# A change to a kernel

A Trainium2 kernel in Tile for eight cores. Each change is traced through the code before it is run; then its result is given, and at the end why.

## The inputs

From the reference program:

~~~python
D_MODEL = 1024
BATCH = 1
SEQ = 1024
DEPTH = 1
N_MEM = 256
ML_HEADS = 4
ML_DIM = 1024
ML_HEAD_DIM = ML_DIM // ML_HEADS
ML_CHUNK = 128
HG_EXPAND = 128
HG_DIM = 1024
HG_HEADS = HG_DIM // HG_EXPAND
HG_VDIM = HG_DIM // HG_HEADS
HG_CHUNK = 64
X_HEADS = 4
X_HEAD_DIM = D_MODEL // X_HEADS
D_FF = 2816
CONV_W = 3
EPS = 1e-6
IN_SPLITS = (2 * ML_DIM, ML_DIM, ML_DIM, 4 * ML_HEADS,
             HG_DIM, HG_DIM, HG_DIM, HG_DIM, HG_DIM,
             D_MODEL, D_MODEL)
IN_DIM = 4 * ML_DIM + 4 * ML_HEADS + 5 * HG_DIM + 2 * D_MODEL
kernel_name = "hybrid_mlstm_hgrn2_gated_merge_encoder"
_drawn_inputs = setup_float32
def setup_float32(seed: int = 0) -> dict:
    key = jax.random.key(0)
    ks = jax.random.split(key, 26)
    f32 = jnp.float32
    def nrm(k, shape, scale):
        return jax.random.normal(k, shape, f32) * scale
    def gain(k, shape):
        return 1.0 + 0.02 * jax.random.normal(k, shape, f32)
    fbias_mask = jnp.array([0.0, 1.0, 0.0, 1.0], f32)[:, None]
    ml_gate_b = (fbias_mask * jnp.linspace(3.0, 6.0, ML_HEADS, dtype=f32)[None, :])[None] \
        + nrm(ks[6], (DEPTH, 4, ML_HEADS), 0.1)
    return {
        "x": nrm(ks[0], (BATCH, SEQ, D_MODEL), 1.0),
        "mem": nrm(ks[1], (BATCH, N_MEM, D_MODEL), 1.0),
        "norm_mix_g": gain(ks[2], (DEPTH, D_MODEL)),
        "w_in": nrm(ks[3], (DEPTH, D_MODEL, IN_DIM), D_MODEL ** -0.5),
        "ml_conv_w": nrm(ks[4], (DEPTH, CONV_W, 2 * ML_DIM), CONV_W ** -0.5),
        "ml_conv_b": nrm(ks[5], (DEPTH, 2 * ML_DIM), 0.02),
        "ml_gate_b": ml_gate_b,
        "ml_norm_g": gain(ks[7], (DEPTH, ML_DIM)),
        "hg_lb": nrm(ks[8], (2, DEPTH + 1, HG_DIM), 0.1),
        "hg_norm_g": gain(ks[9], (DEPTH, HG_DIM)),
        "w_branch_m": nrm(ks[10], (DEPTH, ML_DIM, D_MODEL), ML_DIM ** -0.5),
        "w_branch_h": nrm(ks[11], (DEPTH, HG_DIM, D_MODEL), HG_DIM ** -0.5),
        "w_out": nrm(ks[12], (DEPTH, D_MODEL, D_MODEL), D_MODEL ** -0.5),
        "norm_x_g": gain(ks[13], (DEPTH, D_MODEL)),
        "norm_mem_g": gain(ks[14], (DEPTH, D_MODEL)),
        "w_q_x": nrm(ks[15], (DEPTH, D_MODEL, D_MODEL), D_MODEL ** -0.5),
        "w_kv_x": nrm(ks[16], (DEPTH, D_MODEL, 2 * D_MODEL), D_MODEL ** -0.5),
        "w_o_x": nrm(ks[17], (DEPTH, D_MODEL, D_MODEL), D_MODEL ** -0.5),
        "norm_ffn_g": gain(ks[18], (DEPTH, D_MODEL)),
        "w_up": nrm(ks[19], (DEPTH, D_MODEL, 2 * D_FF), D_MODEL ** -0.5),
        "ffn_conv_w": nrm(ks[20], (DEPTH, CONV_W, D_FF), CONV_W ** -0.5),
        "ffn_conv_b": nrm(ks[21], (DEPTH, D_FF), 0.02),
        "w_down": nrm(ks[22], (DEPTH, D_FF, D_MODEL), D_FF ** -0.5),
        "norm_final_g": gain(ks[23], (D_MODEL,)),
    }
def setup_float32(seed=0):
    import zlib
    import numpy as np
    out = dict(_drawn_inputs(seed))
    spreads = {}
    factors = {'norm_mix_g': 3.933,
     'ml_conv_b': 64.0,
     'ml_norm_g': 21.671,
     'hg_lb': 8.0,
     'hg_norm_g': 8.0,
     'norm_x_g': 8.0,
     'norm_mem_g': 8.0,
     'norm_ffn_g': 14.424,
     'ffn_conv_b': 19.316,
     'norm_final_g': 8.441}
    for name, (base, spread) in spreads.items():
        noise = np.random.default_rng([zlib.crc32(name.encode()), seed]).standard_normal(out[name].shape)
        drawn = base * np.exp(spread * noise) if base else spread * noise
        out[name] = __import__('jax').numpy.asarray(drawn.astype(out[name].dtype))
    for name, factor in factors.items():
        out[name] = (out[name] * factor).astype(out[name].dtype)
    return out
def setup_inputs():
    return {k: jnp.asarray(v).astype(jnp.bfloat16) for k, v in setup_float32(0).items()}
~~~

## The kernel

This version passes the check below. Parts that the changes do not touch are left out, as marked.

~~~python
from concourse import mybir
import concourse.bass as bass
from concourse.masks import make_identity
from concourse.replica_groups import get_cc_xor_peer_info
F = mybir.dt.float32
B = mybir.dt.bfloat16
H = mybir.dt.float16
I32 = mybir.dt.int32
A = mybir.AluOpType
AF = mybir.ActivationFunctionType
AX = mybir.AxisListType
ALL8 = ("core_a", "core_b", "hbm")
GRP = [list(range(8))]
EPS = 1e-6
NEG = -1.0e30
def input_shard_spec():
    return {
        "ml_norm_g": (None, ("core_a", "core_b")),
        "hg_norm_g": (None, ALL8),
        "hg_lb": (None, None, ALL8),
    }
class K:
    pass
def rsqrt_pool(g, out, v):
    g.nc.gpsimd.tensor_tensor(out, v, g.mhalf[:, 0 : out.shape[1]], A.pow)
def setup_consts(g):
    nc, cp = g.nc, g.cp
    g.idb = cp.tile([128, 128], B, name="idb")
    make_identity(nc, g.idb[:])
    g.idh = cp.tile([128, 128], H, name="idh")
    make_identity(nc, g.idh[:])
    g.idf = cp.tile([128, 128], F, name="idf")
    make_identity(nc, g.idf[:])
    g.mhalf = cp.tile([128, 16], F, name="mhalf")
    nc.vector.memset(g.mhalf[:], -0.5)
    g.onesf = cp.tile([128, 128], F, name="onesf")
    nc.vector.memset(g.onesf[:], 1.0)
    g.onesh = cp.tile([128, 128], H, name="onesh")
    nc.vector.memset(g.onesh[:], 1.0)
    g.onesb = cp.tile([128, 1], B, name="onesb")
    nc.vector.memset(g.onesb[:], 1.0)
    g.le = cp.tile([128, 128], F, name="le")
    g.ge = cp.tile([128, 128], F, name="ge")
    nc.gpsimd.affine_select(out=g.le[:], in_=g.onesf[:], pattern=[[1, 128]], compare_op=A.is_ge, fill=0.0, base=0, channel_multiplier=-1)
    nc.gpsimd.affine_select(out=g.ge[:], in_=g.onesf[:], pattern=[[-1, 128]], compare_op=A.is_ge, fill=0.0, base=0, channel_multiplier=1)
    g.zrow = cp.tile([128, 1], F, name="zrow")
    nc.vector.memset(g.zrow[:], 0.0)
    off = g.vpar * 64
    g.sel = cp.tile([40, 8], F, name="sel")
# ... lines 50 to 52 left out
    g.esel = cp.tile([128, 64], F, name="esel")
    nc.vector.tensor_copy(g.esel[:], g.idf[:, bass.ds(off, 64)])
    g.mown = []
    for d, m in ((0, g.le), (1, g.ge)):
        t = cp.tile([128, 64], F, name=f"mown{d}")
        nc.vector.tensor_scalar(t[:], m[:, bass.ds(off, 64)], -NEG, NEG, A.mult, A.add)
        g.mown.append(t)
def load_params(g, part):
    nc, cp, ins = g.nc, g.cp, g.ins
    v = lambda n: ins[n].rearrange("a (r c) -> (a r) c", c=128)
    if part == 0:
        rowa = cp.tile([8, 128], B, name="rowa")
# ... lines 65 to 67 left out
        t = cp.tile([128, 8], F, name="gmix")
# ... lines 69 to 71 left out
    if part == 1:
        g.rows = rows = cp.tile([78, 128], B, name="rows")
# ... lines 74 to 78 left out
        g.gb = cp.tile([128, 16], B, name="gb")
        nc.sync.dma_start(out=g.gb[:], in_=ins["ml_gate_b"].rearrange("a g h -> a (g h)").to_broadcast([128, 16]))
        g.hgn = cp.tile([128, 128], B, name="hgn")
        nc.sync.dma_start(out=g.hgn[:], in_=ins["hg_norm_g"][:, :].to_broadcast([128, 128]))
        return
    g.frow = cp.tile([104, 128], B, name="frow")
# ... lines 85 to 88 left out
def make_params(g, part):
# ... lines 90 to 94 left out
    p = cp.tile([128, n], F, name=f"prm{part}")
# ... lines 96 to 101 left out
    g.lb = cp.tile([128, 2], F, name="lb")
    dlt = cp.tile([128, 2], F, name="dlt")
# ... lines 104 to 106 left out
    g.olb = cp.tile([128, 2], F, name="olb")
    nc.vector.tensor_scalar(g.olb[:], g.lb[:], -1.0, 1.0, A.mult, A.add)
    g.nolb = cp.tile([128, 2], F, name="nolb")
    nc.vector.tensor_scalar(g.nolb[:], g.lb[:], 1.0, -1.0, A.mult, A.add)
    g.cw = cp.tile([128, 2, 4, 2], F, name="cw")
    g.mln = cp.tile([128, 2], F, name="mln")
    cw = p[:, 6:70].rearrange("p (j i r) -> p i j r", i=2, r=8)
    for r, (tile_i, half) in enumerate(((g.vpid, g.vpar), (g.vhd * 2 + (1 - g.vpar), 1 - g.vpar))):
        nc.vector.tensor_copy(g.cw[:, :, :, r : r + 1], cw[:, :, :, bass.ds(tile_i, 1)])
        nc.vector.tensor_copy(g.mln[:, r : r + 1], p[:, 4:6][:, bass.ds(half, 1)])
    g.ng["mem"] = p[:, 70:78]
def norm_stats(g, tiles, pool, jt=("t2k", 2)):
    nc = g.nc
    n = len(tiles)
    ss = pool.tile([128, n], F, tag="nss", bufs=4, name="nss")
    rs = pool.tile([128, n], F, tag="nrs", bufs=4, name="nrs")
    for i, t in enumerate(tiles):
        jk = pool.tile([128, 1024], B, tag=jt[0], bufs=jt[1], name=jt[0])
# ... lines 125 to 131 left out
def norm_scale(g, tiles, rs, pool, xt=("xh", 8)):
    nc = g.nc
    xn = []
    for i, t in enumerate(tiles):
        xh = pool.tile([128, 1024], H, tag=xt[0], bufs=xt[1], name=xt[0])
        nc.vector.tensor_scalar(xh[:], t, rs[:, i : i + 1], None, A.mult)
        xn.append(xh)
    return xn
def norm_cols(g, xn, dst, gain, ptag="ps"):
# ... lines 141 to 143 left out
    for k0 in range(0, 8, kk):
        pt = ps_tile(g, ptag)
        pb = pt[:].bitcast(H).rearrange("p (k t) -> p k t", k=kk)
        for k in range(k0, k0 + kk):
            for i, t in enumerate(xn):
                nc.tensor.transpose(pb[:, k - k0, i * 128 : (i + 1) * 128], t[:, k * 128 : (k + 1) * 128], g.idh[:])
        for k in range(k0, k0 + kk):
            if k % 2 == 0:
                nc.vector.tensor_scalar(dst(k), pb[:, k - k0], gain[:, k : k + 1], None, A.mult)
            else:
                nc.scalar.activation(dst(k), pb[:, k - k0], AF.Copy, scale=gain[:, k : k + 1])
def ps_tile(g, tag="ps"):
    return g.pp.tile([128, 512], F, tag=tag, bufs=g.psb[tag], name=tag)
def proj_T(g, w, c0, rhs_of, n, tag="ps"):
    pt = ps_tile(g, tag)
    for k in range(8):
        g.nc.tensor.matmul(pt[:, 0:n], w[:, k, c0 : c0 + 128], rhs_of(k), start=k == 0, stop=k == 7)
    return pt
def kernel(tc, ins, outs):
    nc = tc.nc
    g = K()
    g.nc, g.tc, g.ins, g.outs = nc, tc, ins, outs
    g.spid = nc.sync.partition_id()
    g.vpid = nc.vector.partition_id()
    g.apid = nc.scalar.partition_id()
    g.shd = g.spid // 2
    g.vhd = g.vpid // 2
    g.vpar = g.vpid % 2
    g.tpar = nc.tensor.partition_id() % 2
    with tc.sbuf_pool(name="cp", bufs=1) as cp, tc.sbuf_pool(name="wp", bufs=2) as wp:
        g.cp, g.wp = cp, wp
        g.kvr = cp.tile([128, 8, 512], H, name="kvr")
        g.rg = cp.tile([128, 8, 256], H, name="rg")
        g.rym = cp.tile([128, 8, 128], H, name="rym")
        g.gate = cp.tile([1, 1, 1], F, name="gate")
        g.ryh = cp.tile([128, 8, 128], H, name="ryh")
        g.W = {}
        g.w2cm = None
        g.w4cm = tc.sbuf_pool(name="w4p", bufs=4, side="right", reuse_waits="tile")
        g.w4p = g.w4cm.__enter__()
        phase1(g)
        phase2(g)
        g.w2cm.__exit__(None, None, None)
        g.e_cm.__exit__(None, None, None)
        g.w4cm.__exit__(None, None, None)
def phase1(g):
    nc, tc, ins = g.nc, g.tc, g.ins
    with tc.psum_pool(name="pp1", bufs=6) as pp, tc.sbuf_pool(name="p1", bufs=1) as p1:
        g.pp, g.p1 = pp, p1
        g.psb = {"ps": 3, "h": 2, "g": 1}
        z_cm = tc.sbuf_pool(name="zp", bufs=1, side="right")
        zp = z_cm.__enter__()
        g.zp = zp
        x_cm = tc.sbuf_pool(name="xp", bufs=1)
        xp = x_cm.__enter__()
        g.xp = xp
        xt = []
        for i in range(4):
            t = xp.tile([128, 2, 1024], B, tag="xt", bufs=4, name="xt")
            nc.sync.dma_start(out=t[:], in_=ins["x"][0, i * 256 : (i + 1) * 256, :].rearrange("(b p) c -> p b c", p=128))
            xt += [t[:, 0], t[:, 1]]
        setup_consts(g)
        load_params(g, 0)
        win = ins["w_in"][0].rearrange("(k p) c -> p k c", p=128)
        c128 = g.spid * 128
        def wload(src, tag, bufs, w, pool=zp):
            t = pool.tile([128, 8, w], B, tag=tag, bufs=bufs, name=tag)
            o = 0
            for s, n in src:
                nc.sync.dma_start(out=t[:, :, o : o + n], in_=s)
                o += n
            return t
        wff = wload([(win[:, :, bass.ds(c128 + 5136, 128)], 128)], "w2", 2, 128, xp)
        wfb = wload([(win[:, :, bass.ds(c128 + 6160, 128)], 128)], "w2", 2, 128, xp)
        wg = wload([(win[:, :, 4096:4112], 16)], "wg", 1, 16)
        whq = wload([(win[:, :, bass.ds(c128 + 4112, 128)], 128)], "w4", 4, 128, g.w4p)
        load_params(g, 1)
        wig = wload([(win[:, :, bass.ds(c128 + 7184, 128)], 128), (win[:, :, bass.ds(c128 + 8208, 128)], 128)], "w4", 4, 256, g.w4p)
        oth = (g.shd * 2 + (1 - g.spid % 2)) * 128
        wk = wload([(win[:, :, bass.ds(c128 + 1024, 128)], 128), (win[:, :, bass.ds(c128 + 2048, 128)], 128)], "w4", 4, 256, g.w4p)
        wq = wload([(win[:, :, bass.ds(c128, 128)], 128), (win[:, :, bass.ds(oth, 128)], 128)], "w4", 4, 256, g.w4p)
        wgt = wload([(win[:, :, bass.ds(c128 + 9232, 128)], 128), (win[:, :, bass.ds(c128 + 10256, 128)], 128)], "w4", 4, 256, g.w4p)
        wo = wload([(win[:, :, bass.ds(c128 + 3072, 128)], 128), (win[:, :, bass.ds(oth + 3072, 128)], 128)], "w4", 4, 256, g.w4p)
        wkvs = ins["w_kv_x"][0].rearrange("(k p) c -> p k c", p=128)
        wkv = wload([(wkvs[:, :, bass.ds(c128, 128)], 128), (wkvs[:, :, bass.ds(c128 + 1024, 128)], 128)], "w4", 4, 256, g.w4p)
        load_params(g, 2)
        for n in ("w_branch_m", "w_branch_h"):
            load_w(g, n, g.wp)
        t_cm = tc.sbuf_pool(name="tp", bufs=1, side="right")
        tp = t_cm.__enter__()
        g.tp = tp
        z = zp.tile([128, 8, 1096], H, name="z")
        nc.gpsimd.memset(z[:, :, 0:1], 0.0)
        nc.gpsimd.memset(z[:, :, 1025:1096], 0.0)
        sig = [xp.tile([128, 1024], F, tag="xt", bufs=4, name="xt") for _ in range(2)]
        for hh in range(2):
            tiles = xt[hh * 4 : hh * 4 + 4]
            norm_cols(g, norm_scale(g, tiles, norm_stats(g, tiles, xp), xp), lambda k: z[:, k, 1 + hh * 512 : 513 + hh * 512], g.ng["mix"])
            for s, w in zip(sig, (wff, wfb)):
                pt = proj_T(g, w, 0, lambda k: z[:, k, 1 + hh * 512 : 513 + hh * 512], 512)
                nc.scalar.activation(s[:, hh * 512 : hh * 512 + 512], pt[:], AF.Sigmoid)
        make_params(g, 1)
        off = g.tpar * 64
        zq = [z[:, k, bass.ds(off, 1024)].rearrange("p (s t) -> p s t", t=128) for k in range(8)]
        gp = ps_tile(g)
        for b in range(8):
            for k in range(8):
                nc.tensor.matmul(gp[:, b * 16 : b * 16 + 16], z[:, k, 1 + b * 128 : 129 + b * 128], wg[:, k, :], start=k == 0, stop=k == 7)
        g4 = p1.tile([128, 8, 4], F, name="g4")
        gpv = gp[:, 0:128].rearrange("p (b q h) -> p b q h", b=8, q=4)
        gbv = g.gb[:].rearrange("p (q h) -> p q h", q=4)
        nc.vector.tensor_tensor(g4[:], gpv[:, :, :, bass.ds(g.vhd, 1)].rearrange("p b q h -> p b (q h)"), gbv[:, :, bass.ds(g.vhd, 1)].rearrange("p q h -> p (q h)").unsqueeze(1).to_broadcast([128, 8, 4]), A.add)
        xg = g4[:].rearrange("p b (d q) -> p q d b", q=2)
        ax = p1.tile([128, 2, 8], F, name="ax")
        nc.vector.scalar_tensor_tensor(ax[:], xg[:, 1], -1.0, xg[:, 1], A.mult, A.max)
        sg = p1.tile([128, 2, 8], F, name="sg")
        nc.scalar.activation(sg[:], ax[:], AF.Sigmoid)
        lsg = p1.tile([128, 2, 8], F, name="lsg")
        nc.scalar.activation(lsg[:], sg[:], AF.Ln)
        lf = p1.tile([128, 2, 8], F, name="lf")
        nc.vector.scalar_tensor_tensor(lf[:], xg[:, 1], 0.0, lsg[:], A.min, A.add)
        Pf, kh = [], []
        for d in range(2):
            s = sig[d]
            kk = p1.tile([128, 1024], H, name=f"kh{d}")
            nc.vector.tensor_scalar(kk[:], s[:], g.nolb[:, d : d + 1], g.olb[:, d : d + 1], A.mult, A.add)
            nc.scalar.activation(s[:], s[:], AF.Ln, bias=g.lb[:, d : d + 1], scale=g.olb[:, d : d + 1])
            P = p1.tile([128, 1025], F, name=f"P{d}")
            nc.vector.memset(P[:, 0:1], 0.0)
            nc.vector.tensor_tensor_scan(P[:, 1:1025], g.onesf[:, 0:1].to_broadcast([128, 1024]), s[:], 0.0, A.mult, A.add)
            Pf.append(P)
            kh.append(kk)
        qh = p1.tile([128, 1024], H, name="qh")
        for hh in range(2):
            pt = proj_T(g, whq, 0, lambda k: z[:, k, 1 + hh * 512 : 513 + hh * 512], 512)
            th = tp.tile([128, 512], H, tag="th", bufs=3, name="th")
            nc.scalar.activation(th[:], pt[:], AF.Tanh, scale=0.5)
            nc.vector.scalar_tensor_tensor(qh[:, hh * 512 : hh * 512 + 512], th[:], 1.0, pt[:], A.add, A.mult)
        vh = p1.tile([128, 8, 128], H, name="vh")
        gg = p1.tile([128, 8, 128], H, name="gg")
        for b2 in range(4):
            pt = ps_tile(g)
            for b in (2 * b2, 2 * b2 + 1):
                for k in range(8):
                    nc.tensor.matmul(pt[:, (b % 2) * 256 : (b % 2) * 256 + 256], z[:, k, 1 + b * 128 : 129 + b * 128], wig[:, k, :], start=k == 0, stop=k == 7)
            pv = pt[:].rearrange("p (b x) -> p b x", b=2)
            nc.scalar.copy(vh[:, 2 * b2 : 2 * b2 + 2], pv[:, :, 0:128])
            th = tp.tile([128, 2, 128], H, tag="th", bufs=3, name="th")
            nc.scalar.activation(th[:], pv[:, :, 128:256], AF.Tanh, scale=0.5)
            nc.vector.scalar_tensor_tensor(gg[:, 2 * b2 : 2 * b2 + 2], th[:], 1.0, pv[:, :, 128:256], A.add, A.mult)
        ysend = p1.tile([128, 8, 128], H, name="ysend")
        yhs = p1.tile([128, 8, 128], H, name="yhs")
        ml_gates(g, g4, lf)
        x_cm.__exit__(None, None, None)
        h_cm = tc.sbuf_pool(name="hgp", bufs=2, reuse_waits="tile")
        hp = h_cm.__enter__()
        hg = hgrn(g, hp, Pf, kh, qh, vh, gg, yhs)
        mt = tp.tile([128, 2, 1024], B, tag="row", bufs=2, name="row")
        nc.sync.dma_start(out=mt[:], in_=ins["mem"][0].rearrange("(b p) c -> p b c", p=128))
        og = p1.tile([128, 2, 512], H, name="og")
        gsend = tp.tile([128, 8, 256], H, tag="row", bufs=2, name="row")
        g.wout = []
        def fill():
            yield from ml_proj(g, z, zq, wk, wq, "k")
            mem_rs = norm_stats(g, [mt[:, 0], mt[:, 1]], tp, ("t2h", 6))
            yield
            yield from ml_proj(g, z, zq, wk, wq, "q")
            nc.gpsimd.tensor_tensor(gg[:], gg[:], g.hgn[:].unsqueeze(1).to_broadcast([128, 8, 128]), A.mult)
            ml_diag(g)
            make_params(g, 2)
            for gi in range(2):
                for hh in range(2):
                    pt = proj_T(g, wgt, gi * 128, lambda k: z[:, k, 1 + hh * 512 : 513 + hh * 512], 512)
                    th = tp.tile([128, 4, 128], H, tag="th", bufs=3, name="th")
                    nc.scalar.activation(th[:], pt[:].rearrange("p (s t) -> p s t", t=128), AF.Tanh, scale=0.5)
                    nc.vector.tensor_scalar(gsend[:, hh * 4 : hh * 4 + 4, gi * 128 : gi * 128 + 128], th[:], 0.5, 0.5, A.mult, A.add)
                    yield
            load_wout(g, 0)
            load_wout(g, 1)
            alltoall(g, g.rg, gsend)
            mem_n = norm_scale(g, [mt[:, 0], mt[:, 1]], mem_rs, tp, ("t2h", 6))
            mn = tp.tile([128, 8, 256], H, tag="row", bufs=2, name="row")
            norm_cols(g, mem_n, lambda k: mn[:, k, :], g.ng["mem"])
            yield
            for ct in range(2):
                pt = proj_T(g, wo, ct * 128, lambda k: zq[k][:, :, 1:65], 512, "h")
                th = tp.tile([128, 512], H, tag="th", bufs=3, name="th")
                nc.scalar.activation(th[:], pt[:], AF.Tanh, scale=0.5)
                nc.vector.tensor_scalar(og[:, ct], th[:], 1.0, g.mln[:, ct : ct + 1], A.add, A.mult)
                yield
            kv_proj(g, mn, wkv)
            yield
        fl = fill()
        for i, _ in enumerate(hg):
            if i % 5 in (1, 4):
                next(fl, None)
        h_cm.__exit__(None, None, None)
        m_cm = tc.sbuf_pool(name="mlp", bufs=1, reuse_waits="tile")
        mp = m_cm.__enter__()
        scores = ml_scores(g, mp)
        ho = hgrn_out(g, g.o_ps, 0, gg, yhs)
        next(ho)
        next(fl)
        next(ho)
        scores(0)
        scores(1)
        load_wout(g, 2)
        alltoall(g, g.ryh, yhs)
        for j, _ in enumerate(fl):
            scores(2 + j)
        load_wout(g, 3)
        t_cm.__exit__(None, None, None)
        z_cm.__exit__(None, None, None)
        g.e_cm = tc.sbuf_pool(name="ep", bufs=1, side="right", reuse_waits="tile")
        ep = g.e_cm.__enter__()
        g.w2cm = tc.sbuf_pool(name="w2p", bufs=2, side="right", reuse_waits="tile")
        g.w2p = g.w2cm.__enter__()
        kv_gather(g)
        load_w(g, "w_q_x", g.w2p, tag="v", after=g.kvr)
        g.xo = ep.tile([128, 1024], B, name="xo")
        nc.sync.dma_start(out=g.xo[:], in_=ins["x"][0, bass.ds(g.spid * 128, 128), :])
        g.fng = ep.tile([128, 1024], B, name="fng")
        ml_attn(g, mp, scores, 3 + j, og, ysend)
        alltoall(g, g.rym, ysend)
        nc.gpsimd.tensor_copy(g.gate[:, 0, :], ysend[0:1, 7, 127:128])
        m_cm.__exit__(None, None, None)
        load_w(g, "w_o_x", g.w2p, tag="v", after=g.gate)
def alltoall(g, dst, src):
    with g.tc.collective(replica_groups=GRP, shared_outs=[dst[:]], sems=1) as cc:
        (s,) = cc.sems
        inc = cc.remote_dma_broadcast_einops(dst[:], src[:], remote_sem=s, rearrange="R p S f -> S p R f")
        cc.wait_inc(s, inc, acquire=[dst[:]])
def branch(g, w, rhs, pts, og, outs=range(4)):
    for o in outs:
        oc = og * 4 + o
        for kt in range(8):
            g.nc.tensor.matmul(pts[:, o * 128 : o * 128 + 128], g.W[w][:, kt, oc * 128 : oc * 128 + 128], rhs(kt), start=kt == 0, stop=kt == 7)
def load_w(g, name, pool, tag="w", after=None):
    t = pool.tile([128, 8, 1024], B, tag=tag, name=tag)
    if after is not None:
        g.nc.gpsimd.tensor_copy(t[0:1, 0, 0:1], after[0:1, 0, 0:1])
    g.nc.sync.dma_start(out=t[:], in_=g.ins[name][0].rearrange("(k p) c -> p k c", p=128))
    g.W[name] = t
    return t
def load_wout(g, i):
    t = g.w4p.tile([128, 8, 256], B, tag="w4", bufs=4, name="w4")
    v = t[:].rearrange("p a b -> p (a b)").rearrange("p (k c) -> p k c", k=2)
    g.nc.sync.dma_start(out=v, in_=g.ins["w_out"][0].rearrange("(k p) c -> p k c", p=128)[:, 2 * i : 2 * i + 2, :])
    g.wout.append(v)
def ml_proj(g, z, zq, wk, wq, part):
    nc, p1 = g.nc, g.p1
    def taps(shp):
        return [g.tp.tile(shp, H, tag="t2h", bufs=6, name="t2h") for _ in range(3)]
    def silu2(y, dst):
        nc.vector.tensor_tensor(y[1][:], y[1][:], y[0][:], A.add)
        nc.vector.tensor_tensor(y[1][:], y[1][:], y[2][:], A.add)
        nc.scalar.activation(y[0][:], y[1][:], AF.Tanh, scale=0.5)
        nc.vector.tensor_scalar(y[0][:], y[0][:], 1.0, None, A.add)
        nc.vector.tensor_tensor(dst, y[0][:], y[1][:], A.mult)
    if part == "k":
        g.kv2 = p1.tile([128, 2, 2048], H, name="kv2")
        y = taps([128, 1024])
        c = lambda j: g.cw[:, 1, j, 0:1]
        nc.vector.memset(y[0][:, 0:1], 0.0)
        nc.vector.memset(y[2][:, 1023:1024], 0.0)
        for hh in range(2):
            pt = proj_T(g, wk, 0, lambda k: z[:, k, 1 + hh * 512 : 513 + hh * 512], 512)
            o = hh * 512
            nc.scalar.activation(y[1][:, o : o + 512], pt[:], AF.Identity, scale=c(1), bias=c(3))
            n = 512 - hh
            nc.scalar.activation(y[0][:, o + 1 : o + 1 + n], pt[:, 0:n], AF.Copy, scale=c(0))
            f = 1 - hh
            nc.scalar.activation(y[2][:, o - 1 + f : o + 511], pt[:, f:512], AF.Copy, scale=c(2))
            yield
        silu2(y, g.kv2[:, 0, 0:1024])
        for b4 in range(2):
            pt = ps_tile(g)
            for b in range(4):
                for k in range(8):
                    t0 = 1 + (b4 * 4 + b) * 128
                    nc.tensor.matmul(pt[:, b * 128 : b * 128 + 128], z[:, k, t0 : t0 + 128], wk[:, k, 128:256], start=k == 0, stop=k == 7)
            nc.vector.tensor_copy(g.kv2[:, 0, 1024 + b4 * 512 : 1536 + b4 * 512], pt[:])
            if b4 == 0:
                yield
        with g.tc.collective(replica_groups=GRP, shared_outs=[g.kv2[:, 1]], sems=2) as cc:
            arrived, passed = cc.sems
            note = cc.remote_sem_update_broadcast(passed).ins
            for arm in g.tc.SwitchCoreId([mybir.EngineType.Pool]):
                peer = get_cc_xor_peer_info(arm.logical, 1, node_id_4=arm.node_id_4)
                cc.remote_dma_fused([
                    bass.RemoteDMATransfer(
                        dma_engine_mask=peer.peer_dma_mask,
                        srcs=[g.kv2[:, 0]],
                        dsts=[bass.Dst(g.kv2[:, 1], rid=peer.peer_routing_id, pnc=peer.peer_pid, write_sem=arrived.sem)],
                    )
                ])
            cc.wait_inc(arrived, 16, acquire=[g.kv2[:, 1]])
            cc.wait_inc(passed, note.remote_sem_inc(), acquire=[g.kv2[:, 1]])
        yield
    elif part == "q":
        g.qT = p1.tile([128, 2, 512], H, name="qT")
        for ct in range(2):
            y = taps([128, 8, 64])
            c = lambda j: g.cw[:, 0, j, ct : ct + 1]
            for hh in range(2):
                pt = proj_T(g, wq, ct * 128, lambda k: zq[k][:, hh * 4 : hh * 4 + 4, 0:66], 264)
                pv = pt[:, 0:264].rearrange("p (s t) -> p s t", t=66)
                hs = slice(hh * 4, hh * 4 + 4)
                nc.scalar.activation(y[1][:, hs, :], pv[:, :, 1:65], AF.Identity, scale=c(1), bias=c(3))
                nc.scalar.activation(y[0][:, hs, :], pv[:, :, 0:64], AF.Copy, scale=c(0))
                nc.scalar.activation(y[2][:, hs, :], pv[:, :, 2:66], AF.Copy, scale=c(2))
                if hh == 0:
                    yield
            silu2(y, g.qT[:, ct, :].rearrange("p (s t) -> p s t", t=64))
            yield
def hgrn(g, hp, Pf, kh, qh, vh, gg, yhs):
    nc = g.nc
    C80 = 80.0
    o_ps = [g.pp.tile([128, 4, 128], F, tag="o", bufs=2, name="o") for _ in range(2)]
    Kt = [hp.tile([128, 8, 4, 64], B, tag=f"Kt{d}", bufs=1, name=f"Kt{d}") for d in range(2)]
    att = [hp.tile([128, 8, 128], B, tag=f"att{d}", bufs=1, name=f"att{d}") for d in range(2)]
    dec = []
    for d in range(2):
        nc.gpsimd.memset(Kt[d][:], 0.0)
        nc.gpsimd.memset(att[d][:], 0.0)
        pv = Pf[d][:, 0:1024].rearrange("p (c t) -> p c t", t=128)[:, :, 0]
        pn = Pf[d][:, 1:1025].rearrange("p (c t) -> p c t", t=128)[:, :, 127]
        dd = hp.tile([128, 8], F, tag=f"dec{d}", bufs=1, name=f"dec{d}")
        nc.vector.tensor_tensor(dd[:], pn, pv, A.subtract)
        nc.scalar.activation(dd[:], dd[:], AF.Exp)
        dec.append(dd)
    started = [False] * 2
    S32 = [None, None]
    for step, (d, hf) in enumerate(((0, 0), (1, 1), (0, 1), (1, 0))):
        P = Pf[d]
        eng = nc.vector if step < 1 else nc.gpsimd
        t0 = hf * 512
        so = 1 - d
        seq = P[:, t0 + so : t0 + so + 512]
        q = qh[:, t0 : t0 + 512]
        kk = kh[d][:, t0 : t0 + 512]
        sgn = 1.0 if d == 0 else -1.0
        r16 = P[:, t0 : t0 + 512].rearrange("p (i t) -> p i t", t=16)[:, :, 8]
        pm = P[:, t0 : t0 + 512].rearrange("p (c t) -> p c t", t=128)
        pr = pm[:, :, 64]
        p0 = pm[:, :, 0]
        pe = P[:, t0 + 1 : t0 + 513].rearrange("p (c t) -> p c t", t=128)[:, :, 127]
        def arg(ref, nblk, blk, eng):
            a = hp.tile([128, 512], F, tag="arg", bufs=3, name="arg")
            eng.tensor_tensor(a[:].rearrange("p (c t) -> p c t", t=blk), seq.rearrange("p (c t) -> p c t", t=blk), ref.unsqueeze(2).to_broadcast([128, nblk, blk]), A.subtract)
            return a
        def ex(src, scale, shp):
            e = hp.tile(shp, B, tag="ex", bufs=3, name="ex")
            nc.scalar.activation(e[:], src, AF.Exp, scale=scale)
            return e
        a = arg(r16, 32, 16, eng)
        nc.vector.tensor_scalar(a[:], a[:], C80, -C80, A.min, A.max)
        e = ex(a[:], sgn, [128, 512])
        Qt = hp.tile([128, 512], B, tag="Qt", name="Qt")
        nc.vector.tensor_tensor(Qt[:], e[:], q, A.mult)
        yield
        ak = hp.tile([128, 8, 160], F, tag="ak", bufs=2, name="ak")
        r4 = r16.rearrange("p (c i) -> p c i", i=4)
        sq4 = seq.rearrange("p (c t) -> p c t", t=64)
        segs = []
        o = 0
        for i in range(4):
            lo, hi = (0, 16 * (i + 1)) if d == 0 else (16 * i, 64)
            n = hi - lo
            eng.tensor_tensor(ak[:, :, o : o + n], sq4[:, :, lo:hi], r4[:, :, i : i + 1].to_broadcast([128, 8, n]), A.subtract)
            segs.append((o, n, lo, hi))
            o += n
        if d == 0:
            nc.vector.tensor_scalar(ak[:], ak[:], -C80, None, A.max)
        else:
            nc.vector.tensor_scalar(ak[:], ak[:], C80, None, A.min)
        yield
        ek = hp.tile([128, 8, 160], B, tag="ek", bufs=2, name="ek")
        nc.scalar.activation(ek[:], ak[:], AF.Exp, scale=-sgn)
        k4 = kk.rearrange("p (c t) -> p c t", t=64)
        for i, (o, n, lo, hi) in enumerate(segs):
            nc.vector.tensor_tensor(Kt[d][:, :, i, lo:hi], ek[:, :, o : o + n], k4[:, :, lo:hi], A.mult)
        yield
        a = arg(pr, 4, 128, nc.gpsimd)
        av = a[:].rearrange("p (c h t) -> p c h t", h=2, t=64)
        qv = q.rearrange("p (c h t) -> p c h t", h=2, t=64)
        kv = kk.rearrange("p (c h t) -> p c h t", h=2, t=64)
        kh_, qh_ = (0, 1) if d == 0 else (1, 0)
        e = ex(av[:, :, kh_], -sgn, [128, 4, 64])
        Kx = hp.tile([128, 4, 64], B, tag="Kx", name="Kx")
        nc.vector.tensor_tensor(Kx[:], e[:], kv[:, :, kh_], A.mult)
        e = ex(av[:, :, qh_], sgn, [128, 4, 64])
        Qx = hp.tile([128, 4, 64], B, tag="Qx", name="Qx")
        nc.vector.tensor_tensor(Qx[:], e[:], qv[:, :, qh_], A.mult)
        yield
        a0 = arg(p0, 4, 128, nc.gpsimd)
        a1 = arg(pe, 4, 128, nc.gpsimd)
        eq = ex(a0[:] if d == 0 else a1[:], sgn, [128, 512])
        Qc = hp.tile([128, 512], B, tag="Qc", name="Qc")
        nc.vector.tensor_tensor(Qc[:], eq[:], q, A.mult)
        ed = ex(a1[:] if d == 0 else a0[:], -sgn, [128, 512])
        Kd = hp.tile([128, 512], B, tag="Kd", name="Kd")
        nc.vector.tensor_tensor(Kd[:], ed[:], kk, A.mult)
        yield
        pt = ps_tile(g, "h")
        for c in range(8):
            for i in range(4):
                col = (c // 2) * 128 + (c % 2) * 64 + i * 16
                nc.tensor.matmul(pt[(c % 2) * 64 : (c % 2) * 64 + 64, col : col + 16], Kt[d][:, c, i, :], Qt[:, c * 64 + i * 16 : c * 64 + i * 16 + 16], start=True, stop=True)
        for c in range(4):
            nc.tensor.matmul(pt[kh_ * 64 : kh_ * 64 + 64, c * 128 + qh_ * 64 : c * 128 + qh_ * 64 + 64], Kx[:, c, :], Qx[:, c, :], start=True, stop=True)
        pv = pt[:].rearrange("p (c h t) -> p c h t", h=2, t=64)
        ad = att[d][:, hf * 4 : hf * 4 + 4, :].rearrange("p c (h t) -> p c h t", h=2)
        msk = (g.le if d == 0 else g.ge)[:].bitcast(I32).rearrange("p (h t) -> p h t", h=2)
        for hh in range(2):
            ps_ = slice(hh * 64, hh * 64 + 64)
            nc.vector.copy_predicated(ad[ps_, :, hh], msk[ps_, hh].unsqueeze(1).to_broadcast([64, 4, 64]), pv[ps_, :, hh])
        ps_ = slice(kh_ * 64, kh_ * 64 + 64)
        (nc.scalar.copy if step < 3 else nc.vector.tensor_copy)(ad[ps_, :, qh_], pv[ps_, :, qh_])
        yield
        pt = ps_tile(g, "h")
        pb = pt[:].bitcast(B)
        for c in range(4):
            nc.tensor.transpose(pb[:, c * 128 : c * 128 + 128], Kd[:, c * 128 : c * 128 + 128], g.idb[:])
        kdn = hp.tile([128, 4, 128], B, tag="kdn", name="kdn")
# ... lines 569 to 574 left out
        for c in order:
# ... lines 576 to 582 left out
            if has_state:
                Sb = hp.tile([128, 128], B, tag=f"Sb{d}", bufs=3, name=f"Sb{d}")
                nc.scalar.copy(Sb[:], S32[d][:])
                nc.tensor.matmul(ot, Qc[:, c * 128 : c * 128 + 128], Sb[:], start=False, stop=last and c == order[3])
            Sn = hp.tile([128, 128], F, tag=f"S{d}", bufs=3, name=f"S{d}")
# ... lines 588 to 596 left out
def hgrn_out(g, o_ps, hf, gg, yhs):
    nc, tp = g.nc, g.tp
    ss = tp.tile([128, 4], F, tag="hss", bufs=2, name="hss")
    jk = tp.tile([128, 4, 128], F, tag="t2h", bufs=6, name="t2h")
# ... lines 601 to 603 left out
    rs = tp.tile([128, 4], F, tag="hrs", bufs=2, name="hrs")
    rsqrt_pool(g, rs[:], ss[:])
    yield
    y = tp.tile([128, 4, 128], H, tag="th", bufs=3, name="th")
# ... lines 608 to 614 left out
def ml_gates(g, g4, lf):
    nc = g.nc
    mp = g.p1
    off = g.vpar * 64
    g.acol, g.mbc, g.ad, Bns = [], [], [], []
    g.emo = mp.tile([128, 8], F, name="emo")
    ac = mp.tile([128, 40], F, name="ac")
    nc.vector.memset(ac[:], 0.0)
    rev = lambda d, t: t if d == 0 else t[:, ::-1]
    for d in range(2):
# ... lines 625 to 628 left out
        tot = mp.tile([128, 8], F, name=f"tot{d}")
        nc.vector.tensor_copy(tot[:], pt[:, 8:16])
        inc = mp.tile([128, 8], F, name=f"inc{d}")
        nc.vector.tensor_tensor_scan(rev(d, inc[:]), g.onesf[:, 0:8], rev(d, tot[:]), 0.0, A.mult, A.add)
        nc.vector.tensor_tensor(inc[:], inc[:], tot[:], A.subtract)
        Bn = mp.tile([128, 8], F, name=f"Bn{d}")
# ... lines 635 to 641 left out
    R = mp.tile([40, 128], F, name="R")
    bm = mp.tile([40, 1], F, name="bm")
    cr = mp.tile([1, 40], F, name="cr")
# ... lines 645 to 656 left out
    cc = mp.tile([40, 1], F, name="cc")
    nc.vector.tensor_copy(cc[:], pr[0:40, 64:65])
    Ro = mp.tile([40, 64], F, name="Ro")
    nc.vector.tensor_scalar(Ro[:], R[:, bass.ds(off, 64)], cc[:], None, A.max)
    X = g.tp.tile([40, 8, 64], F, tag="row", bufs=2, name="row")
    nc.vector.tensor_tensor(X[:], Ro[:].unsqueeze(1).to_broadcast([40, 8, 64]), g.sel[:].unsqueeze(2).to_broadcast([40, 8, 64]), A.mult)
    for d in range(2):
# ... lines 664 to 666 left out
        mb = mp.tile([128, 512], F, name=f"mbc{d}")
# ... lines 668 to 675 left out
        em = mp.tile([128, 4], F, name=f"em{d}")
# ... lines 677 to 680 left out
def ml_diag(g):
    nc = g.nc
    for d in range(2):
        ad = g.p1.tile([128, 8, 64], F, name=f"ad{d}")
        bc = lambda a, ax: a.unsqueeze(ax).to_broadcast([128, 8, 64])
        nc.gpsimd.tensor_tensor(ad[:], bc(g.acol[d], 2), g.mbc[d][:].rearrange("p (j t) -> p j t", t=64), A.subtract)
        nc.gpsimd.tensor_tensor(ad[:], ad[:], bc(g.mown[d][:], 1), A.add)
        g.ad.append(ad)
def kv_proj(g, mn, wkv):
    nc, tc = g.nc, g.tc
    g.kvs = kvs = g.p1.tile([128, 512], H, name="kvs")
    pt = proj_T(g, wkv, 0, lambda k: mn[:, k, :], 256)
    for m in range(2):
        for k in range(8):
            nc.tensor.matmul(pt[:, 256 + m * 128 : 384 + m * 128], mn[:, k, m * 128 : m * 128 + 128], wkv[:, k, 128:256], start=k == 0, stop=k == 7)
    nc.scalar.copy(kvs[:], pt[:])
def kv_gather(g):
    tc, kvs = g.tc, g.kvs
    with tc.collective(replica_groups=GRP, shared_outs=[g.kvr[:]], sems=1) as cc:
        (s,) = cc.sems
        inc = cc.remote_dma_broadcast_einops(g.kvr[:], kvs[:], remote_sem=s, repeat="R p f -> S p R f")
        cc.wait_inc(s, inc, acquire=[g.kvr[:]])
def ml_scores(g, mp):
    nc = g.nc
    SC = 1.0 / 64
    g.Ps = []
    for d in range(2):
        D = mp.tile([128, 4608], B, name=f"D{d}")
# ... lines 709 to 714 left out
    def fill(j):
        if j < 7:
            nc.scalar.activation(g.Ps[0][:, j, (j + 1) * 64 : 512], g.mbc[0][:, (j + 1) * 64 : 512], AF.Exp, bias=g.acol[0][:, j : j + 1], scale=-1.0)
        if j > 0:
            nc.scalar.activation(g.Ps[1][:, j, 0 : j * 64], g.mbc[1][:, 0 : j * 64], AF.Exp, bias=g.acol[1][:, j : j + 1], scale=-1.0)
        sp = ps_tile(g)
        for ct in range(2):
            nc.tensor.matmul(sp[:], g.kv2[:, ct, j * 128 : j * 128 + 128], g.qT[:, ct, :], start=ct == 0, stop=ct == 1)
        nc.vector.scalar_tensor_tensor(g.Ps[0][:, j, j * 64 : 512], sp[:, j * 64 : 512], SC, g.Ps[0][:, j, j * 64 : 512], A.mult, A.mult)
        nc.vector.scalar_tensor_tensor(g.Ps[1][:, j, 0 : (j + 1) * 64], sp[:, 0 : (j + 1) * 64], SC, g.Ps[1][:, j, 0 : (j + 1) * 64], A.mult, A.mult)
    return fill
def ml_attn(g, mp, scores, j0, og, ysend):
    nc = g.nc
    Ps = g.Ps
    ym = mp.tile([128, 4, 256], H, name="ym")
    num = [[None] * 4, [None] * 4]
    for d, tag in ((0, "o"), (1, "h")):
        for pair in range(2):
            pt = g.pp.tile([128, 512], F, tag=tag, bufs=2, name=tag)
# ... lines 734 to 736 left out
    h1 = mp.tile([128, 4, 256], F, name="h1")
    def pv(j, d, ts):
        for t in ts:
            lhs = Ps[d][:, j, t * 128 : t * 128 + 128]
            if d == 0:
                first, last = j == 0 and t % 2 == 0, j == 2 * t + 1 and t % 2 == 1
            else:
                first, last = j == 4 * (t // 2) and t % 2 == 0, j == 7 and t % 2 == 1
            nc.tensor.matmul(num[d][t], lhs, g.kv2[:, :, 1024 + j * 128 : 1152 + j * 128], start=first, stop=last)
            c = 2 * (t % 2) + d
            nc.tensor.matmul(den[t // 2][:, c : c + 1], lhs, g.onesb[:], start=j == 0 and d == 0 and t % 2 == 0, stop=j == 7 and d == 1 and t % 2 == 1)
    for j in range(8):
        if j0 + j < 8:
            scores(j0 + j)
        pv(j, 0, range(j // 2, 4))
        pv(j, 1, range(0 if j < 4 else 2, j // 2 + 1))
# ... lines 753 to 756 left out
    mh = mp.tile([128, 2], F, name="mh")
    nc.gpsimd.tensor_copy(mh[:], g.kvr[:, 0, 0:2])
    nc.gpsimd.memset(mh[:], -0.5)
    for t0 in (2, 0):
        rr = mp.tile([128, 4], F, tag="rr", bufs=2, name="rr")
# ... lines 762 to 765 left out
        ss = mp.tile([128, 2], F, tag="mss", bufs=2, name="mss")
        for i in range(2):
            t = t0 + i
            h0 = mp.tile([128, 256], F, tag="h0", bufs=4, name="h0")
# ... lines 770 to 773 left out
        rs = mp.tile([128, 2], F, tag="mrs", bufs=2, name="mrs")
# ... lines 775 to 786 left out
        for ct in range(2):
            dst = ysend[:, 2 * t0 : 2 * t0 + 4, :][:, :, bass.ds((g.vpar if ct == 0 else 1 - g.vpar) * 64, 64)]
            cs = lambda v: v.rearrange("p (s t) -> p s t", t=64)
            nc.vector.tensor_tensor(dst, cs(pb[:, ct * 256 : ct * 256 + 256]), cs(og[:, ct, t0 * 128 : t0 * 128 + 256]), A.mult)
    pl = ps_tile(g, "g")
    branch(g, "w_branch_h", lambda kt: g.ryh[:, kt, :], pl, 1, (2, 3))
    one = mp.tile([128, 1], F, name="one")
    nc.vector.tensor_copy(one[:], ysend[:, 3, 127:128])
    nc.vector.memset(one[:], 1.0)
    for pt, a, b, o in ((ph[0], 0, 4, 0), (ph[1], 0, 2, 4), (pl, 2, 4, 4)):
        v = g.rg[:, o + a : o + b, 128:256]
        nc.vector.scalar_tensor_tensor(v, pt[:, a * 128 : b * 128].rearrange("p (o t) -> p o t", t=128), one[:], v, A.mult, A.mult)
def rs_of(g, x, pool, cuts=(0, 512, 1024)):
    nc = g.nc
    n = len(cuts) - 1
    ss = pool.tile([128, n], F, tag="rss", bufs=2, name="rss")
    v = pool.tile([128, n], F, tag="rv", bufs=2, name="rv")
    for h in range(n):
        jk = pool.tile([128, 512], B, tag="rjk", bufs=2, name="rjk")
        nc.scalar.activation(jk[:, 0 : cuts[h + 1] - cuts[h]], x[:, cuts[h] : cuts[h + 1]], AF.Square, accum_out=ss[:, h : h + 1])
        nc.vector.tensor_scalar(v[:, h : h + 1], ss[:, h : h + 1], v[:, h - 1 : h] if h else 1024 * EPS, 1.0 / 1024 if h == n - 1 else None, A.add, *([A.mult] if h == n - 1 else []))
    rs = pool.tile([128, 1], F, tag="rrs", bufs=2, name="rrs")
    rsqrt_pool(g, rs[:], v[:, n - 1 : n])
    return rs
def x_T(g, x, ident, gain, dst):
    nc = g.nc
    for h in range(2):
        pt = ps_tile(g)
        for k in range(4):
            nc.tensor.matmul(pt[:, k * 128 : k * 128 + 128], x[:, (h * 4 + k) * 128 : (h * 4 + k + 1) * 128], ident[:], start=True, stop=True)
        nc.vector.tensor_tensor(dst(h), pt[:].rearrange("p (k t) -> p k t", t=128), gain[:, h * 4 : h * 4 + 4].unsqueeze(2).to_broadcast([128, 4, 128]), A.mult)
def phase2(g):
    nc, tc, ins = g.nc, g.tc, g.ins
    w2p = g.w2p
    with tc.psum_pool(name="pp2", bufs=6, reuse_waits="tile") as pp, tc.sbuf_pool(name="w3p", bufs=3, reuse_waits="tile") as w3p, tc.sbuf_pool(name="p2", bufs=1, reuse_waits="tile") as p2:
        g.pp = pp
        g.psb = {"ps": 6}
        W = g.W
# ... lines 825 to 829 left out
        def load_up(i, after):
            t = slots[i][0].tile([128, 8, 1024], B, tag=slots[i][1], name=slots[i][1])
            nc.gpsimd.tensor_copy(t[0:1, 0, 0:1], after)
            nc.sync.dma_start(out=t[:, :, 0 : cols[i][1]], in_=up[:, :, cols[i][0] : cols[i][0] + cols[i][1]])
            UP.append(t)
# ... lines 835 to 837 left out
        mg = p2.tile([128, 8, 128], H, name="mg")
        for og in range(2):
            pm = ps_tile(g)
            branch(g, "w_branch_m", lambda kt: g.rym[:, 2 * (kt // 2) : 2 * (kt // 2) + 2, (kt % 2) * 64 : (kt % 2) * 64 + 64], pm, og)
            t0 = p2.tile([128, 4, 128], F, tag="mt", bufs=2, name="mt")
            nc.vector.tensor_tensor(t0[:], pm[:].rearrange("p (o t) -> p o t", t=128), g.rg[:, og * 4 : og * 4 + 4, 0:128], A.mult)
            nc.vector.tensor_tensor(mg[:, og * 4 : og * 4 + 4, :], t0[:], g.rg[:, og * 4 : og * 4 + 4, 128:256], A.add)
        def dense_res(lhsT_of, nk, w_of, res, dst):
            for h in range(2):
                pt = ps_tile(g)
                for k in range(nk):
                    nc.tensor.matmul(pt[:], lhsT_of(k), w_of(k)[:, h * 512 : h * 512 + 512], start=k == 0, stop=k == nk - 1)
                nc.vector.tensor_tensor(dst[:, h * 512 : h * 512 + 512], pt[:], res[:, h * 512 : h * 512 + 512], A.add)
        x1 = p2.tile([128, 1024], H, name="x1")
        dense_res(lambda k: mg[:, k, :], 8, lambda k: g.wout[k // 2][:, k % 2], g.xo, x1)
        uT = p2.tile([128, 8, 128], H, name="uT")
# ... lines 854 to 856 left out
        qx = p2.tile([128, 8, 128], H, name="qx")
        mx = p2.tile([128, 4], F, name="mx")
        sm = p2.tile([128, 4], F, name="sm")
        pr = p2.tile([128, 4, 256], B, name="pr")
        pT = p2.tile([128, 8, 128], B, name="pT")
        aT = p2.tile([128, 8, 128], B, name="aT")
        x2 = p2.tile([128, 1024], H, name="x2")
        def cols4(pt, w_of, act, n=4, halves=(0, 1)):
            for kh in halves:
                for o in range(n):
                    for k in range(kh * 4, kh * 4 + 4):
                        nc.tensor.matmul(pt[:, o * 128 : o * 128 + 128], w_of(o, k), act(k), start=o == 0 and k == 0, stop=o == n - 1 and k == 7)
        def query(og, kh):
            cols4(pq[og], lambda o, k: W["w_q_x"][:, k, (og * 4 + o) * 128 : (og * 4 + o) * 128 + 128], lambda k: uT[:, k, :], halves=(kh,))
            if kh:
                (nc.vector.tensor_copy if og else nc.scalar.copy)(qx[:, og * 4 : og * 4 + 4, :], pq[og][:].rearrange("p (o t) -> p o t", t=128))
        def probs(hp_):
            sp = ps_tile(g)
# ... lines 875 to 886 left out
        def probs_T(hp_):
            pt = ps_tile(g)
            pb = pt[:].bitcast(B)
            for i in range(4):
                hx, m = 2 * hp_ + i // 2, i % 2
                nc.tensor.transpose(pb[:, i * 128 : i * 128 + 128], pr[:, hx, m * 128 : m * 128 + 128], g.idb[:])
            (nc.vector.tensor_copy if hp_ else nc.scalar.copy)(pT[:, hp_ * 4 : hp_ * 4 + 4, :], pb[:, 0:512].rearrange("p (k t) -> p k t", t=128))
        def attend(hp_):
            pt = ps_tile(g)
            for o in range(4):
                ct = hp_ * 4 + o
                hx = ct // 2
                for m in range(2):
                    nc.tensor.matmul(pt[:, o * 128 : o * 128 + 128], g.kvr[:, ct, 256 + m * 128 : 384 + m * 128], pT[:, hx * 2 + m, :], start=m == 0, stop=m == 1)
            (nc.scalar.copy if hp_ else nc.vector.tensor_copy)(aT[:, hp_ * 4 : hp_ * 4 + 4, :], pt[:].rearrange("p (o t) -> p o t", t=128))
        def project(kh, h):
            for k in range(kh * 4, kh * 4 + 4):
                nc.tensor.matmul(pw[h][:], aT[:, k, :], W["w_o_x"][:, k, h * 512 : h * 512 + 512], start=k == 0, stop=k == 7)
        pq = [ps_tile(g) for _ in range(2)]
        for og, kh in ((0, 0), (0, 1), (1, 0)):
            query(og, kh)
        probs(0)
        query(1, 1)
# ... lines 910 to 912 left out
        pw = [g.pp.tile([128, 512], F, tag="o", bufs=2, name="o") for _ in range(2)]
# ... lines 914 to 920 left out
        xr = p2.tile([128, 8, 128], H, name="xr")
        x_T(g, x2, g.idh, g.ng["ffn"], lambda h: xr[:, h * 4 : h * 4 + 4, :])
        rs = rs_of(g, x2, p2)
        dg = p2.tile([128, 128], H, name="dg")
        nc.vector.tensor_scalar(dg[:], g.idh[:], rs[:], None, A.mult)
        bT = p2.tile([128, 22, 128], B, name="bT")
        def up_b(b4):
            pt = ps_tile(g)
            n = min(4, 22 - b4 * 4)
            tile_of = lambda o: UP[(b4 * 4 + o) // 8][:, :, ((b4 * 4 + o) % 8) * 128 : ((b4 * 4 + o) % 8) * 128 + 128]
            cols4(pt, lambda o, k: tile_of(o)[:, k, :], lambda k: xr[:, k, :], n)
            return pt, n
# ... lines 933 to 935 left out
        rsb = p2.tile([128, 128], H, name="rsb")
        nc.vector.tensor_copy(rsb[:], prs[:, 0:128])
        vT = p2.tile([128, 8, 130], H, name="vT")
        nc.vector.tensor_tensor(vT[:, :, 1:129], xr[:], rsb[:].unsqueeze(1).to_broadcast([128, 8, 128]), A.mult)
        es = p2.tile([128, 8, 2], H, name="es")
        nc.vector.tensor_copy(es[:, :, 0:1], vT[:, :, 1:2])
        nc.vector.tensor_copy(es[:, :, 1:2], vT[:, :, 128:129])
        er = p2.tile([128, 10, 16], H, name="er")
# ... lines 944 to 952 left out
        for b4 in range(6):
            pt, n = first_b if b4 == 0 else up_b(b4)
            nc.vector.tensor_tensor(bT[:, b4 * 4 : b4 * 4 + n, :], pt[:, 0 : n * 128].rearrange("p (o t) -> p o t", t=128), rsb[:].unsqueeze(1).to_broadcast([128, n, 128]), A.mult)
            if b4 == 2:
                for c in range(3):
                    t = g.w4p.tile([128, 8, 256], B, tag="w4", bufs=4, name="w4")
# ... lines 959 to 961 left out
                for k0, n, pl, tg in ((0, 8, w2p, "v"), (8, 8, w2p, "v"), (16, 6, w3p, "u")):
                    t = pl.tile([128, 8, 1024], B, tag=tg, name=tg)
# ... lines 964 to 968 left out
        hT = p2.tile([128, 22, 128], B, name="hT")
        for a3 in range(8):
            pt = ps_tile(g)
            n = min(3, 22 - a3 * 3)
            cv = p2.tile([128, 3, 128], F, tag="cv", bufs=3, name="cv")
            ge = p2.tile([128, 3, 128], B, tag="ge", bufs=3, name="ge")
# ... lines 975 to 987 left out
        x3 = p2.tile([128, 1024], F, name="x3")
        pts = [g.pp.tile([128, 512], F, tag="o", bufs=2, name="o") for _ in range(2)]
        for k, h in [(k, h) for k in range(16) for h in range(2)] + [(k, h) for h in range(2) for k in range(16, 22)]:
                nc.tensor.matmul(pts[h][:], hT[:, k, :], DN[k // 8][:, k % 8, h * 512 : h * 512 + 512], start=k == 0, stop=k == 21)
        yo = p2.tile([128, 1024], B, name="yo")
        ot = w3p.tile([128, 2, 8, 512], B, tag="u", name="u")
# ... lines 994 to 997 left out
        xg = p2.tile([128, 512], F, name="xg")
# ... lines 999 to 1009 left out
~~~

## The check

Each version is built for the chip and then run in the instruction-level simulator with its race detector on. The run must end, and the outputs must be finite and agree with the reference within bounds. A version can fail by a data race, a semaphore race, a deadlock, NaN or inf, wrong values, a read of memory that it has not written, or a refusal by the build. The simulator fills memory that was never written with NaN and refuses most reads of bytes that still belong to an earlier tile. Tile gives a tile its slot at its first write; tiles of one tag take their slots in the order in which the code first writes them, while other ready work may be reordered; a deadlock over slots is found when the kernel is built.

## Change 1, to the kernel above

~~~diff
--- before.py
+++ after.py
@@ -345,12 +345,12 @@
         next(ho)
         next(fl)
         next(ho)
-        scores(0)
-        scores(1)
+        for j in range(3):
+            scores(j)
         load_wout(g, 2)
         alltoall(g, g.ryh, yhs)
-        for j, _ in enumerate(fl):
-            scores(2 + j)
+        for _ in fl:
+            pass
         load_wout(g, 3)
         t_cm.__exit__(None, None, None)
         z_cm.__exit__(None, None, None)
~~~

### Trace

1. The diff has two hunks of edits in `phase1`.
 - `scores(0)` and `scores(1)` become `for j in range(3): scores(j)`. Touched: the "ps" PSUM tag (`g.psb` gives 3 slots), `g.Ps[0]`, `g.Ps[1]`, and the Python name `j`.
 - `for j, _ in enumerate(fl): scores(2 + j)` becomes `for _ in fl: pass`. Touched: the scores issued between filler pieces, and again `j`. No semaphore, pool, tag or shape is edited.

2. First hunk. Trips j = 0, 1, 2 call `fill(0)`, `fill(1)`, `fill(2)`. Each call takes one `ps_tile(g)` and runs two matmuls into `sp[:]`, 512 fp32 columns, which is one 2 KiB bank, with `start=ct == 0, stop=ct == 1`. Two `scalar_tensor_tensor` instructions then read it. Do three calls in a row exhaust the 3 "ps" slots? Each tile's last readers are those two vector instructions, which wait on no later "ps" tile, so slots come back in order. No cycle arises here.

3. Does `scores(2)` read its operands too early? It reads `g.kv2[:, ct, 256:384]` and `g.qT[:, ct, :]`. `scores(0)` already stood at this point and reads the same `g.qT` and other columns of the same two `kv2` planes. In `fill()` of `phase1` both names are made by the `ml_proj` calls, ahead of `make_params(g, 2)` and of `alltoall(g, g.rg, gsend)`. For j = 2 the bias `g.acol[0][:, 2:3]` and `g.mbc` come from `ml_gates`, called before `hgrn`. This access closes.

4. Second hunk, the drain. `for _ in fl: pass` runs the generator to its end, so the `og` writes and `kv_proj(g, mn, wkv)` are still issued before `t_cm.__exit__` and `kv_gather(g)`. No filler work is lost.

5. Who uses `j` afterwards? The unchanged call is `ml_attn(g, mp, scores, 3 + j, og, ysend)`. Before the change, T remaining pieces left j = T - 1: scores 0..T+1 had been issued and the call passed T + 2, the next one. T depends partly on yields of `hgrn` among its omitted lines, but it cancels out of this relation. Now `_` is the drain's variable and j stays 2 from `range(3)`, so the call passes 5. The next score needed is 3.

6. In `ml_attn` the loop is `if j0 + j < 8: scores(j0 + j)` with j0 = 5.
 - j = 0 issues `scores(5)`.
 - j = 1 issues `scores(6)`.
 - j = 2 issues `scores(7)`.
 - j = 3 gives 8, so nothing; likewise up to j = 7.

 The issued set is {0, 1, 2, 5, 6, 7}. Scores 3 and 4 are absent from the printed code on every core.

7. Are rows 3 and 4 of `Ps` read? At j = 3, `pv(3, 0, range(1, 4))` takes `lhs = Ps[0][:, 3, t * 128 : t * 128 + 128]` for t = 1, 2, 3. At t = 2 that is columns 256..383. The printed writer of those bytes is `fill(3)`: the Exp into `g.Ps[0][:, 3, 256:512]`, then the multiply over `192:512`. Neither is issued. `pv(3, 1, range(0, 2))` likewise reads `Ps[1][:, 3, 0:256]`, whose columns 0..191 come from the Exp in `fill(3)`. Row 4 has the same hole: `pv(4, 0, range(2, 4))` reads `Ps[0][:, 4, 384:512]` at t = 3, left without `fill(4)`.

8. Could something else write those bytes? `D = mp.tile([128, 4608], B, ...)` is followed by omitted lines of `ml_scores`, which set up `g.Ps`. The size 4608 = 8 x 576 fits a diagonal view, since row j at column j * 64 lies at element j * 576. Whether those lines also fill the whole tile is not visible. If only the diagonal and its neighbouring blocks are set, columns 320..383 of row 3 still hold bytes of earlier tiles or NaN fill: `mlp` opens with `reuse_waits="tile"` after `hgp` and `xp` were closed. If the whole tile is cleared, rows 3 and 4 contribute zero off the diagonal and an unscaled exponential on it, giving wrong numerators and denominators.

9. Does the hole reach an output? `num[d][t]` and `den[t // 2]` accumulate these operands, and `ysend` is built from the attention and sent by `alltoall(g, g.rym, ysend)`. The mixing result depends on it.

10. The remaining places: `pv` for rows 0, 1, 2 finds all its scores issued, and rows 5, 6, 7 are issued five trips ahead of their use. `load_wout(g, 2)`, `load_wout(g, 3)` and the collectives keep their order. None adds a fault.

11. Ranking: the certain fault is that `scores(3)` and `scores(4)` never run because `3 + j` is now 5. It is first met at the row 3 matmuls of `pv`, which read `Ps` bytes with no printed writer. The forecast is a refused read of memory that this version has not written; finite wrong values are the alternative if an omitted line clears all of `D`.

Verdict before the run: it reads memory that it has not written, or goes out of bounds (chance of passing: 2 in 100).

### Result

The version read memory that it had not written, or went out of bounds.

~~~text
concourse.bass_interp.WorkerFailure: Worker process crashed during simulation: 1 (exit code 1), 4 (exit code 1), 8 (exit code 1)
Worker 1 raised RuntimeError: Attempt to read data for sbuf tensor D0_2009 (id: 254) accessed memory that's potentially conflicting with
- Kt0_706 (line 463, id: 118)
(The other workers' errors are in this exception's `raised`, and on stderr.)
~~~

## Trying a fix

Steps 5 to 7 found this fault. Worker 1's D0_2009 is the `D0` tile behind `g.Ps[0]`, and Kt0_706 the earlier `hgrn` tile on its bytes. The likely reader is the row 3 matmul. `ml_attn` must start at score 3, one past the last `j`.

~~~diff
--- before.py
+++ after.py
@@ -364,5 +364,5 @@
         nc.sync.dma_start(out=g.xo[:], in_=ins["x"][0, bass.ds(g.spid * 128, 128), :])
         g.fng = ep.tile([128, 1024], B, name="fng")
-        ml_attn(g, mp, scores, 3 + j, og, ysend)
+        ml_attn(g, mp, scores, j + 1, og, ysend)
         alltoall(g, g.rym, ysend)
         nc.gpsimd.tensor_copy(g.gate[:, 0, :], ysend[0:1, 7, 127:128])
~~~

With j = 2 the call passes 3, so the loop issues scores 3 to 7 in its first five trips, each three trips ahead of its `pv`. Every row is then written once before it is read. The five scores' "ps" tiles pass through the tag's slots, each freed by its two vector reads. Left-out lines of `ml_attn` might hold "ps" tiles across the loop, but three scores already ran there in the failing version. A pass is very likely. Chance of passing: 94 in 100.

The patched version passed the check.

The run shows that the check passes once the attention call starts at score 3; it does not show which row raised the message, and the patched version was not run on a chip. The patch cures the fault: scores 3 and 4 are issued again. It adds no ordering and gives up no part of the change. `j + 1` still depends on a leftover loop variable, so another loop over `j` placed before the call would shift it.

## Why change 1 failed

The deciding rule is the code's: every row of `Ps` that `pv` reads needs its `fill` first. Before the change, `enumerate(fl)` protected these lines: it left `j` two below the last score issued, so `3 + j` was the next one. By the code, a chip would accumulate leftover bytes into `num` and `den`; that was not run there.

The trace in hindsight. The forecast of the trace was right. Steps 5, 6 and 7 decided it, and recounted they hold. Step 1 miscounts on a point that decides nothing: the diff prints one hunk, which holds two edits.

Step 8 rested on omitted lines of `ml_scores` and left open whether all of `D` was cleared. The result settles that: part of `D0` still belonged to an earlier tile, so finite wrong values did not come first. That row 3 was the row met remains likely, since the message names only the tiles. The patched version has no hole at row 4 either: its trip 1 issues `scores(4)`.

To carry over. When a loop is rewritten in Python kernel code, find every later use of its loop variable and recompute the value left after the last trip. Then list which indices of the producer are still issued against those the consumer reads.
